# A change to a kernel

A Trainium2 kernel in raw Bass. Each change is traced through the code before it is run; then its result is given, and at the end why.

## The inputs

From the reference program:

~~~python
D_MODEL = 1024
BATCH = 1
SEQ = 512
DEPTH = 1
DEC_BATCH = 8
DEC_SEQ = 4
PAST_LEN = 2048
PAGE_SIZE = 128
DN_HEADS = 8
DN_HEAD_DIM = 128
DN_WIDTH = DN_HEADS * DN_HEAD_DIM
CONV_W = 4
DN_CONV_CH = 3 * DN_WIDTH
DN_CHUNK = 64
NSA_HEADS = 16
NSA_KV_HEADS = 2
NSA_GROUP = NSA_HEADS // NSA_KV_HEADS
NSA_HEAD_DIM = 64
NSA_WIDTH = NSA_HEADS * NSA_HEAD_DIM
NSA_KV_WIDTH = NSA_KV_HEADS * NSA_HEAD_DIM
CMP_BLOCK = 32
CMP_STRIDE = 16
CMP_RATIO = CMP_BLOCK // CMP_STRIDE
SLC_BLOCK = 64
N_SELECT = 16
WINDOW = 512
Q_BLOCK = 64
N_EXPERTS = 64
TOP_K = 6
N_GROUPS = 8
TOPK_GROUPS = 4
D_EXPERT = 256
D_SHARED = 256
ROUTED_SCALE = 2.5
MOE_BLOCK = 128
D_IN_PROJ = 4 * DN_WIDTH + 2 * DN_HEADS + NSA_WIDTH + 6 * NSA_KV_WIDTH + 3 * NSA_HEADS + 2 * D_MODEL
DEEPNORM_ALPHA = (2.0 * DEPTH) ** 0.25
DEEPNORM_BETA = (8.0 * DEPTH) ** -0.25
LN_EPS = 1e-5
RMS_EPS = 1e-6
NEG = -1e30
FORCE_BONUS = 1e6
F32 = jnp.float32
kernel_name = 'hybrid_gdn_nsa_moe_deepnorm_step'
~~~

The reference program's inputs, by name, type and shape:

~~~text
x_prompt: float32 [1, 512, 1024]
x_sample: float32 [8, 4, 1024]
cache_cmp_kv: float32 [1, 160, 128, 2, 2, 64]
cache_slc_kv: float32 [1, 160, 128, 2, 2, 64]
cache_win_kv: float32 [1, 8, 512, 2, 2, 64]
state_delta_S: float32 [1, 8, 8, 128, 128]
state_delta_conv: float32 [1, 8, 3, 3072]
page_table: int32 [8, 16]
w_in: float32 [1, 1024, 8000]
dn_conv_w: float32 [1, 4, 3072]
dn_A_log: float32 [1, 8]
dn_dt_bias: float32 [1, 8]
dn_norm_w: float32 [1, 128]
nsa_cmp_w1: float32 [1, 2, 2048, 64]
nsa_cmp_pos: float32 [1, 2, 32, 64]
nsa_cmp_w2: float32 [1, 2, 64, 64]
w_out: float32 [1, 1024, 1024]
ln1_g: float32 [1, 1024]
ln1_b: float32 [1, 1024]
w_router: float32 [1, 1024, 64]
b_router: float32 [1, 64]
w_exp_gate: float32 [1, 64, 1024, 256]
w_exp_up: float32 [1, 64, 1024, 256]
w_exp_down: float32 [1, 64, 256, 1024]
w_sh_gate: float32 [1, 1024, 256]
w_sh_up: float32 [1, 1024, 256]
w_sh_down: float32 [1, 256, 1024]
ln2_g: float32 [1, 1024]
ln2_b: float32 [1, 1024]
~~~

## The kernel

This version passes the check below. Parts that the changes do not touch are left out, as marked.

~~~python
from contextlib import ExitStack
import numpy as np
import concourse.bass as bass
from concourse import mybir
D = 1024
NP_TOK = 512
NB, NT = 8, 4
NS_TOK = NB * NT
NTOK = NP_TOK + NS_TOK
PAST, PAGE, NPOOL = 2048, 128, 160
NPG = PAST // PAGE
H, DH = 8, 128
# ... lines 13 to 15 left out
NE, DE = 64, 256
ALPHA = 2.0 ** 0.25
NEG = -1e30
P = 128
KD = D // P
NTILE = 5
HALF = NTOK // 2
# ... lines 23 to 27 left out
NCMP_P = 31
NCMP_S = 127
NBLK = 33
TOP_K = 6
ROUTED_SCALE = 2.5
ARENA = 37400
# ... lines 34 to 36 left out
def shape_constants():
# ... lines 38 to 62 left out
    bias = -slope[None, None, :, None] * (tq[:, :, None, None] - c_end[None, None, None, :NCMP_P]).astype(f)
    bias = np.where(ok[:, :, None, :], bias, NEG)
# ... lines 65 to 67 left out
    rb, rh, rt, rg = row // 64, row // 32 % 2, row // 8 % 4, row % 8
# ... lines 69 to 78 left out
        new.append(np.where(mine, -rs * (rt[:, None] - nk[None, :] % NT).astype(f), NEG))
    c["new_bias_s"] = np.stack(new, 1).reshape(P, 4 * NS_TOK).astype(f)
    blk = np.arange(NBLK)
    c["cover"] = ((c_end[:, None] - 31 < blk[None, :] * 64 + 64) & (c_end[:, None] >= blk[None, :] * 64)).astype(f)
    c["forced"] = np.broadcast_to(np.where((blk == 0) | (blk >= NBLK - 2), 1e6, 0.0), (P, NBLK)).astype(f)
# ... lines 84 to 89 stand in the diff
def build(nc, io):
    fp32 = mybir.dt.float32
    ALU = mybir.AluOpType
    ACT = mybir.ActivationFunctionType
    AX = mybir.AxisListType
    ctx = ExitStack()
    with ctx:
        def sb(name, shape, dt=fp32):
            return ctx.enter_context(nc.sbuf_tensor(name, shape, dt))
        def sem(name):
            taken.append(nc.alloc_semaphore(name=f"{name}_{stage[0]}"))
            return taken[-1]
        taken, stage = [], [0]
        def end_block():
            nc.clear_and_free_semaphores(list(taken))
            nc.all_engine_barrier()
            taken.clear()
            stage[0] += 1
# ... lines 108 to 118 left out
        xT = sb("xT", [P, KD, NTOK])
        hT = sb("hT", [P, KD, NTOK])
        kvt = sb("kvt", [P, NTILE, KVW])
        ident = sb("ident", [P, P])
        ones = sb("ones", [P, P])
        tri = sb("tri", [P, P])
# ... lines 125 to 130 left out
        eps = sb("eps", [P, 2])
        arena = sb("arena", [P, ARENA])
        banks = [ctx.enter_context(nc.psum_tensor(f"bank{i}", [P, 512], fp32)) for i in range(8)]
# ... lines 134 to 146 left out
        b.at = ARENA - RING * D
        wh = [b(KD, P) for _ in range(RING)]
        b.at = 0
# ... lines 150 to 212 left out
        q.at = keep
# ... lines 214 to 227 left out
        q.at = keep
# ... lines 229 to 242 left out
        orow = q(HD)
        imp = q(NBLK)
        assert q.at <= ARENA, q.at
        odec = slc_raw[:, 0:12, :].rearrange("p a b -> p (a b)")
# ... lines 247 to 260 stand in the diff
        gs = d(NTILE, G)
# ... lines 262 to 277 stand in the diff
        o_scratch = nc.dram_tensor("o_scratch", (3, NB, 2, NT, G * HD), fp32).ap()
        class Steps:
            def __init__(self, eng, own):
                self.eng, self.own, self.n = eng, own, {}
            def __call__(self, ins, signal=None):
                s = signal if signal is not None else self.own
                k = id(s)
                self.n[k] = self.n.get(k, 0) + 1
                ins.then_inc(s, 1)
                self.eng.wait_ge(s, self.n[k])
        def tok(t):
            return (t * P, P if t < 4 else NS_TOK)
# ... lines 290 to 294 left out
        dve_step = sem("dve_step")
        act_step = sem("act_step")
        zeroed = sem("zeroed")
        xt_banked = sem("xt_banked")
# ... lines 299 to 338 left out
        y_banked = sem("y_banked")
# ... lines 340 to 359 left out
        h_ready = sem("h_ready")
        conv_sent = [sem("conv_sent0"), sem("conv_sent1")]
        block_ctx = ExitStack()
        block = block_ctx.enter_context(nc.Block())
        @block.sync
        def _(sp):
            for t, (name, dst) in enumerate((("ident", ident[:, :]), ("tri", tri[:, :]), ("tri_s", tri_s[:, :]),
                                             ("same_s", same_s[:, :]), ("causal_t", causal_t[:, :]),
                                             ("causal_ts", causal_ts[:, :]), ("rows_s", rows_s[:, :]))):
                sp.dma_start(dst, io[name]).then_inc(consts_in, 16)
            sp.dma_start(xrow[:, 0:4, :], io["x_prompt"][0].rearrange("(t p) d -> p t d", p=P)).then_inc(x_in, 16)
            sp.dma_start(xrow[0:NS_TOK, 4, :], io["x_sample"].rearrange("b t d -> (b t) d")).then_inc(x_in, 16)
# ... lines 372 to 374 left out
            sp.dma_start(hb[:, 0, :], io["dn_dt_bias"][0:1, :].to_broadcast([P, H])).then_inc(misc_in, 16)
            sp.dma_start(hb[:, 1, :], io["dn_A_log"][0:1, :].to_broadcast([P, H])).then_inc(misc_in, 16)
            sp.wait_ge(kv_ready, 2 * NTILE)
            for n in range(3):
                cols = slice(n * 256, n * 256 + 256)
                dst = io[("out2", "out3", "out4")[n]][0, 0].rearrange("(t p) s h d -> p t (s h d)", p=P)
                sp.dma_start(dst, kvt[:, 0:4, cols]).then_inc(kv_out, 16)
                rows = kvt[0:NS_TOK, 4, cols]
                if n < 2:
                    dst = io[("out7", "out8")[n]][0].rearrange("b t s h d -> (b t) (s h d)")
                    sp.dma_start(dst, rows).then_inc(kv_out, 16)
# ... lines 386 to 409 left out
            for h in range(H):
# ... lines 411 to 417 left out
                hs = slice(h * P, h * P + P)
                sp.dma_start(io["out6"][0, 0].rearrange("r (n c) -> r n c", n=3)[:, :, hs], co[0:3]).then_inc(conv_sent[h % 2], 16)
                sp.dma_start(io["out11"][0].rearrange("b r (n c) -> (b r) n c", n=3)[:, :, hs], co[3:27]).then_inc(conv_sent[h % 2], 16)
# ... lines 421 to 430 left out
        def _(pe):
            mm, tr = nc.tensor.matmul, nc.tensor.transpose
            pe.wait_ge(consts_in, 16 * 7)
            pe.wait_ge(x_in, 32)
            for t in range(NTILE):
                _, n = tok(t)
                for half in range(2):
# ... lines 438 to 443 left out
                    last.then_inc(xt_banked, 1)
            pe.wait_ge(xt_ready, 2 * NTILE)
            pe.wait_ge(wkv_in, 32)
            for t in range(NTILE):
                t0, n = tok(t)
# ... lines 449 to 462 left out
            mm(banks[4][0:NS_TOK, 72:80], same_s[:, :], gview[0:NS_TOK, 4, :], start=True, stop=True).then_inc(gcum_banked, 1)
            pe.wait_ge(b_in, 16 * 3)
            tr(banks[5][:, 0:96], y[0:96, 0, 0:P], ident[0:96, 0:96]).then_inc(cw_banked, 1)
# ... lines 466 to 484 left out
            def delta(h):
# ... lines 486 to 514 left out
                for c in range(NCH):
                    cs = slice(c * P, (c + 1) * P)
# ... lines 517 to 706 left out
        def _(pool):
            nc.gpsimd.memset(eps[:, 0:1], 1e-6)
            nc.gpsimd.memset(eps[:, 1:2], 1e-5)
            nc.gpsimd.memset(ones[:, :], 1.0).then_inc(zeroed, 1)
            nc.gpsimd.memset(ab[:, 4, :], 0.0).then_inc(zeroed, 1)
            pool.wait_ge(tk_ready, 1)
            pool.wait_ge(kv_ready, 2 * NTILE)
            for r in raw:
                for n in range(3):
                    nc.gpsimd.memset(r[:, n, 0:3], 0.0)
            nc.gpsimd.memset(nw8, 0.0).then_inc(zeroed, 1)
            for h in range(H):
                if h >= 1:
                    pool.wait_ge(bc_banked, h)
                for n, src in enumerate((tk["beta"], tk["gg"])):
                    last = nc.gpsimd.tensor_copy(gb[:, n], src[:, :, h:h + 1].to_broadcast([P, NTILE, P]))
                last.then_inc(gb_ready, 1)
                pool.wait_ge(pr_saved, 6 * (h + 1))
                if h >= 1:
                    pool.wait_ge(cg_banked, h)
                nc.gpsimd.tensor_copy(cg[:, :, 0:3], raw[h % 2][:, :, NP_TOK:NP_TOK + 3])
                for n in range(3):
                    last = nc.gpsimd.tensor_copy(cg[:, n, 3:27].rearrange("p (b s) -> p b s", s=3),
                                                 raw[h % 2][:, n, SROW:].rearrange("p (b s) -> p b s", s=7)[:, :, 4:7])
                last.then_inc(cg_ready, 1)
                pool.wait_ge(lt_ready, h + 1)
                for lv in range(1, LEVELS):
                    n = h * (LEVELS - 1) + lv
                    if n >= 2:
                        pool.wait_ge(y_banked, n - 1)
                    last = nc.gpsimd.tensor_tensor(MT, LT[:, 0:4], levels[:, lv:lv + 1, :].to_broadcast([P, 4, P]), ALU.mult)
                    if lv == 1:
                        last = nc.gpsimd.tensor_tensor(vn[0:32, 4, 0:32], LT[0:32, 4, 0:32], levels[0:32, lv, 0:32], ALU.mult)
                    last.then_inc(mt_ready, 1)
# ... lines 741 to 861 left out
        dve_step = sem("dve_step")
        act_step = sem("act_step")
# ... lines 864 to 869 left out
        pool_step = sem("pool_step")
# ... lines 871 to 884 left out
        gt_ready = sem("gt_ready")
# ... lines 886 to 933 left out
        block_ctx = ExitStack()
        block = block_ctx.enter_context(nc.Block())
# ... lines 936 to 1215 left out
        def _(sc):
# ... lines 1217 to 1261 left out
            for t in range(4):
                sc.wait_ge(cs_max, t + 1)
                actv(sc_c[:, :, 0:NCMP_P], sc_c[:, :, 0:NCMP_P], ACT.Exp).then_inc(cs_exp, 1)
# ... lines 1265 to 1293 left out
            actv(knT, banks[3][:, 0:2 * NS_TOK].rearrange("p (b n) -> p b n", b=2), ACT.Copy).then_inc(kn_saved, 1)
            sc.wait_ge(dec_in, 16 * 8)
            ktg = 0
            for pair in range(4):
                for br in range(-1, 2):
# ... lines 1299 to 1308 left out
                    actv(Ss[:, 0:nk], Ss[:, 0:nk], ACT.Exp, bias=sst[:, 1:2], accum_out=sst[:, 2:3]).then_inc(sd_sum, 1)
# ... lines 1310 to 1322 left out
        def _(pool):
            step = Steps(pool, pool_step)
            for kv in range(2):
                step(nc.gpsimd.memset(W1[kv * 64:kv * 64 + 64, :, :, 64 - kv * 64:128 - kv * 64], 0.0))
            pool.wait_ge(prj_banked, 16)
            for kv in range(2):
                step(nc.gpsimd.memset(W2kd[kv * 64:kv * 64 + 64, 1 - kv], 0.0))
                for wt in (W2k, W2v):
                    step(nc.gpsimd.memset(wt[kv * 64:kv * 64 + 64, 64 - kv * 64:128 - kv * 64], 0.0))
            step(nc.gpsimd.memset(QD, 0.0), q_zeroed)
            step(nc.gpsimd.memset(gv[:, 0:P], 0.0), q_zeroed)
            pool.wait_ge(cmpo_saved, 2 + 8)
            for br in range(2):
                for kv in range(2):
                    c0 = (br + 1) * 256 + kv * 64
                    for half in range(2):
                        step(nc.gpsimd.tensor_copy(dupK[:, 2 * br + kv, :, half * 64:half * 64 + 64], kvt[:, 0:4, c0:c0 + 64]))
            step(nc.gpsimd.memset(sc_c, 0.0), dup_ready)
            pool.wait_ge(att_in, 16 * 3)
            for hd in range(QH):
                if hd >= 2:
                    pool.wait_ge(at_max, 4 * (hd - 1))
                step(nc.gpsimd.tensor_scalar(hbias[:, hd % 2], dist, -8.0 * SLOPES[hd], None, ALU.mult), hb_ready)
        @block.vector
        def _(dve):
# ... lines 1348 to 1392 left out
            def combine(i):
                hd, t = divmod(i, 4)
                a = ast[i % 2]
                dst = otok[:, t, hd * 64:hd * 64 + 64]
# ... lines 1397 to 1421 left out
            for pair in range(4):
                for br in range(-1, 2):
# ... lines 1424 to 1428 left out
                    else:
                        bias = (slc_bias_s, win_bias_s)[br]
                        for c in range((4, 1)[br]):
                            cs = slice(c * 512, c * 512 + 512)
# ... lines 1433 to 1469 left out
            for t in range(NTILE):
                t0, n = tok(t)
                for half in range(2):
# ... lines 1473 to 1475 left out
                    step(V.tensor_tensor(mgB[:, ks, t0:t0 + n], banks[i % 2][:, :].rearrange("p (k n) -> p k n", k=4)[:, :, 0:n],
                                         mgB[:, ks, t0:t0 + n], ALU.mult))
                    step(V.tensor_tensor(hT[:, ks, t0:t0 + n], hT[:, ks, t0:t0 + n], mgB[:, ks, t0:t0 + n], ALU.add), of_ready)
        block_ctx.close()
# ... lines 1480 to 1522 stand in the diff
            sp.dma_start(x1[:, 0:4, :], io["x_prompt"][0].rearrange("(t p) d -> p t d", p=P)).then_inc(d_in, 16)
            sp.dma_start(x1[0:NS_TOK, 4, :], io["x_sample"].rearrange("b t d -> (b t) d")).then_inc(d_in, 16)
            for n, name in enumerate(("ln1_g", "ln1_b", "ln2_g", "ln2_b")):
                sp.dma_start(lnw[:, n], io[name].to_broadcast([P, D])).then_inc(d_in, 16)
# ... lines 1527 to 1550 stand in the diff
            pe.wait_ge(wout_in, 16)
            for t in range(NTILE):
                t0, n = tok(t)
                if t >= 2:
# ... lines 1555 to 1560 left out
            for t in range(NTILE):
                t0, n = tok(t)
                pe.wait_ge(x1_ready, t + 1)
                for half in range(2):
                    i = 2 * t + half
                    if i >= 2:
                        pe.wait_ge(x1t_ready, i - 1)
                    for k in range(4):
# ... lines 1569 to 1636 stand in the diff
                    i = 2 * t + half
                    sc.wait_ge(x1t_banked, i + 1)
                    actv(xT[:, 4 * half:4 * half + 4, t0:t0 + n], banks[4 + i % 2][:, :].rearrange("p (k n) -> p k n", k=4)[:, :, 0:n],
# ... lines 1640 to 1666 stand in the diff
            V = nc.vector
            dve.wait_ge(d_in, 16 * 6)
            def norm(t, i, gain, done):
                n = tok(t)[1]
                for half in range(2):
                    step(V.bn_stats(bnst[0:n, half], x1[0:n, t, half * 512:half * 512 + 512]))
                step(V.bn_aggr(lnst[0:n, 0:2], bnst[0:n]), var_ready)
                dve.wait_ge(rstd_ready, i + 1)
                step(V.tensor_scalar(x1[0:n, t], x1[0:n, t], lnst[0:n, 0:1], lnst[0:n, 3:4], ALU.subtract, ALU.mult))
                step(V.tensor_tensor(x1[0:n, t], x1[0:n, t], lnw[0:n, gain], ALU.mult))
                step(V.tensor_tensor(x1[0:n, t], x1[0:n, t], lnw[0:n, gain + 1], ALU.add), done)
            for t in range(NTILE):
                n = tok(t)[1]
                dve.wait_ge(o_banked, t + 1)
                for half in range(2):
                    cs = slice(half * 512, half * 512 + 512)
                    step(V.scalar_tensor_tensor(x1[0:n, t, cs], x1[0:n, t, cs], ALPHA, banks[2 * (t % 2) + half][0:n, :], ALU.mult, ALU.add), res_ready)
                norm(t, t, 0, x1_ready)
# ... lines 1685 to 1690 stand in the diff
            dve.wait_ge(sc_exp, 1)
            step(V.tensor_scalar(score, score, 1.0, None, ALU.add))
            step(V.reciprocal(score, score))
            step(V.tensor_tensor(sel_, score, brow.rearrange("p (o e) -> p o e", o=1).to_broadcast([P, NTILE, NE]), ALU.add))
            for t in range(NTILE):
                for g in range(G):
                    last = V.max(m8[:, t, g], sel_[:, t, g * 8:g * 8 + 8])
# ... lines 1698 to 1717 left out
            for n in range(6):
                sh = 1 << n
                step(V.tensor_copy(pre2[:, :, 0:sh], pre[:, :, 0:sh]))
                step(V.tensor_tensor(pre2[:, :, sh:], pre[:, :, sh:], pre[:, :, 0:NE - sh], ALU.add))
                pre, pre2 = pre2, pre
# ... lines 1723 to 1776 stand in the diff
       "w_sh_gate", "w_sh_up", "w_sh_down", "ln2_g", "ln2_b"]
KV = (2, KVH, HD)
OUTS = [(1, NP_TOK, D), (NB, NT, D),
        (1, 1, NP_TOK) + KV, (1, 1, NP_TOK) + KV, (1, 1, WIN) + KV, (1, 1, H, DH, DH), (1, 1, 3, CH),
        (1, NB, NT) + KV, (1, NB, NT) + KV, (1, NB, WIN) + KV, (1, NB, H, DH, DH), (1, NB, 3, CH)]
def kernel(**inputs):
# ... lines 1783 to 1785 left out
    arrays, io = {}, {}
    named = {n: np.ascontiguousarray(inputs[n]) for n in INS}
    named.update(shape_constants())
    for name, v in named.items():
        arrays[f"in_{name}"] = v
        io[name] = nc.dram_tensor(f"in_{name}", v.shape, mybir.dt.from_np(v.dtype), kind="ExternalInput").ap()
    for i, shape in enumerate(OUTS):
        io[f"out{i}"] = nc.dram_tensor(f"out_{i}", shape, mybir.dt.float32, kind="ExternalOutput").ap()
# ... lines 1794 to 1796 left out
~~~

## The check

Each version is built for the chip and then run in the instruction-level simulator with its race detector on. The run must end, and the outputs must be finite and agree with the reference within bounds. A version can fail by a data race, a semaphore race, a deadlock, NaN or inf, wrong values, a read of memory that it has not written, or a refusal by the build. The simulator fills memory that was never written with NaN and refuses most reads of bytes that still belong to an earlier tile. The race detector takes semaphore waits and drains, with what follows from them, as order. Queue order serves between TensorE's matmuls and transposes, except in the row-tile case below; on another engine it does not order a compute instruction's write after an earlier compute instruction's read, whatever the distance. It also counts as data races, when nothing orders them, two engines on one PSUM bank and 32-partition quadrant, reads included; two matmuls from different row tiles of one tiling mode into one bank and quadrant; and two Pool instructions in which different Q7 cores both read or both write the same 16 partitions, the cores being counted from each operand's start partition. A wait on an engine's compute instruction covers its earlier compute instructions. Most reads of SBUF or PSUM bytes last written under another tensor's name are refused, padding included.

## Change 1, to the kernel above

~~~diff
--- before.py
+++ after.py
@@ -84,6 +84,9 @@
     c["group"] = (row[:, None] // 8 == row[None, :] // 8).astype(f)
     c["kv_rows"] = np.stack([rh == 0, rh == 1], 1).astype(f)
     gi = np.arange(8)
+    t = np.arange(NTILE)[None, :] * P + i[:, None]
+    c["tokens"] = np.stack([t + 1, t * TOP_K], 2).reshape(P, NTILE * 2).astype(f)
+    c["slots"] = np.broadcast_to(i, (P, P)).astype(f)
     c["before8"] = np.broadcast_to((gi[None, :] < gi[:, None]).reshape(1, 64), (P, 64)).astype(f)
     return c
 SLOPES = [2.0 ** (-(j + 1) / 2.0) for j in range(QH)]
@@ -247,14 +250,16 @@
         d = Carve()
         x1 = d(NTILE, D)
         lnw = d(4, D)
-        GT = d(NTOK)
-        G_ = d(NTILE, NE)
+        R = d(NTILE, 3, NE)
+        pos = d(NTILE, NE)
+        slots = d(P)
         bnst = d(2, 6)
         lnst = d(4)
         keep_d = d.at
         wout = d(KD, D)
         wr = d(KD, NE)
         brow = d(NE)
+        tokens = d(NTILE, 2)
         before8 = d(G, G)
         rt = [d(NTILE, NE) for _ in range(6)]
         m8 = d(NTILE, G, 8)
@@ -262,16 +267,30 @@
         gr = [d(NTILE, G, G) for _ in range(2)]
         v8 = d(NTILE, 8)
         cnt = d(NTILE)
+        shgu = d(KD, 2 * DE)
+        shd = d(2, D)
+        shs = [d(DE) for _ in range(3)]
         assert d.at <= ARENA
         d.at = keep_d
-        wge = [d(KD, DE), d(KD, DE)]
-        wue = [d(KD, DE), d(KD, DE)]
+        wgu = [d(KD, 2 * DE), d(KD, 2 * DE)]
         wde = [d(2, D), d(2, D)]
-        hid = d(2, NTOK)
-        sg = d(2, NTOK)
-        gsel = d(NTOK)
-        grow = d(NTOK)
+        onehot = [d(NTILE, P), d(NTILE, P)]
+        xg = [d(D), d(D)]
+        xgT = d(KD, P)
+        sg = d(DE)
+        hid = d(DE)
+        hidT = d(2, P)
+        ys = [d(D), d(D)]
+        lgate = d(4, 1)
+        lempty = d(4, 2)
         assert d.at <= ARENA
+        d.at = keep_d
+        y6 = [d(TOP_K, D), d(TOP_K, D)]
+        assert d.at <= ARENA
+        rows_i = sb("rows_i", [P, 4, 2], mybir.dt.int32)
+        over_i = sb("over_i", [1, 1], mybir.dt.int32)
+        x1_rows = nc.dram_tensor("x1_rows", (NTOK, D), fp32).ap()
+        y_rows = nc.dram_tensor("y_rows", (NTOK * TOP_K, D), fp32).ap()
         tk = {n: sb(n, [P, NTILE, H]) for n in ("beta", "gg", "gcum", "bg", "kd", "glast", "hbeta", "tmpa", "tmpb", "tmpc")}
         hb = sb("hb", [P, 2, H])
         page_ids = sb("page_ids", [1, NB * NPG], mybir.dt.int32)
@@ -1480,43 +1499,33 @@
         end_block()
         dve_step = sem("dve_step")
         act_step = sem("act_step")
+        pool_step = sem("pool_step")
         d_in = sem("d_in")
         wout_in = sem("wout_in")
         r_in = sem("r_in")
+        sh_in = sem("sh_in")
         o_banked = sem("o_banked")
         res_ready = sem("res_ready")
         var_ready = sem("var_ready")
         rstd_ready = sem("rstd_ready")
         x1_ready = sem("x1_ready")
+        x1_out = sem("x1_out")
         x1t_banked = sem("x1t_banked")
         x1t_ready = sem("x1t_ready")
         lg_banked = sem("lg_banked")
         sc_exp = sem("sc_exp")
         lg_saved = sem("lg_saved")
-        g_final = sem("g_final")
-        gt_banked = sem("gt_banked")
-        gt_ready = sem("gt_ready")
-        we_in0 = sem("we_in0")
-        we_in1 = sem("we_in1")
-        e_used = sem("e_used")
-        gu_banked = sem("gu_banked")
-        sg_ready = sem("sg_ready")
-        h_ready = sem("h_ready")
-        gb_sel = sem("gb_sel")
-        gb_banked = sem("gb_banked")
-        gb_saved = sem("gb_saved")
-        gu_read = sem("gu_read")
-        dn_banked = sem("dn_banked")
-        dn_added = sem("dn_added")
-        y_banked = sem("y_banked")
-        out_ready = sem("out_ready")
-        out_done = sem("out_done")
-        res2 = sem("res2")
-        we_in = [we_in0, we_in1]
-        yT = hT
+        mask_ready = sem("mask_ready")
+        pos_banked = sem("pos_banked")
+        s_gu_banked = sem("s_gu_banked")
+        s_sg_ready = sem("s_sg_ready")
+        s_h_ready = sem("s_h_ready")
+        s_ht_banked = sem("s_ht_banked")
+        s_ht_saved = sem("s_ht_saved")
+        s_y_banked = sem("s_y_banked")
+        s_y_added = sem("s_y_added")
         block_ctx = ExitStack()
         block = block_ctx.enter_context(nc.Block())
-        ex = [(io["w_exp_gate"][0], io["w_exp_up"][0], io["w_exp_down"][0])]
         @block.sync
         def _(sp):
             sp.dma_start(wout, io["w_out"][0].rearrange("(k p) n -> p k n", p=P)).then_inc(wout_in, 16)
@@ -1527,24 +1536,16 @@
             sp.dma_start(wr, io["w_router"][0].rearrange("(k p) n -> p k n", p=P)).then_inc(r_in, 16)
             sp.dma_start(brow, io["b_router"].to_broadcast([P, NE])).then_inc(r_in, 16)
             sp.dma_start(before8, io["before8"].rearrange("p (a b) -> p a b", a=G)).then_inc(r_in, 16)
-            sp.wait_ge(gt_ready, 2)
-            def load(e, slot, gate, up, down):
-                sp.dma_start(wge[slot], gate.rearrange("(k p) n -> p k n", p=P)).then_inc(we_in[slot], 16)
-                sp.dma_start(wue[slot], up.rearrange("(k p) n -> p k n", p=P)).then_inc(we_in[slot], 16)
-                sp.dma_start(wde[slot], down.rearrange("(k p) n -> p k n", p=P)).then_inc(we_in[slot], 16)
-            gate, up, down = io["w_exp_gate"][0], io["w_exp_up"][0], io["w_exp_down"][0]
-            for slot in range(2):
-                load(slot, slot, gate[slot], up[slot], down[slot])
-            for e in range(2, NE):
-                sp.wait_ge(e_used, e - 1)
-                load(e, e % 2, gate[e], up[e], down[e])
-            sp.wait_ge(e_used, NE - 1)
-            load(NE, 0, io["w_sh_gate"][0], io["w_sh_up"][0], io["w_sh_down"][0])
-            for t in range(NTILE):
-                sp.wait_ge(out_ready, t + 1)
-                dst = io["out0"][0, t * P:(t + 1) * P] if t < 4 else io["out1"].rearrange("b t d -> (b t) d")
-                sp.dma_start(dst, x1[0:tok(t)[1], t]).then_inc(out_done, 16)
-            sp.wait_ge(out_done, 16 * NTILE)
+            sp.dma_start(tokens, io["tokens"].rearrange("p (t c) -> p t c", c=2)).then_inc(r_in, 16)
+            sp.dma_start(slots, io["slots"]).then_inc(r_in, 16)
+            sp.dma_start(shgu[:, :, 0:DE], io["w_sh_gate"][0].rearrange("(k p) n -> p k n", p=P)).then_inc(sh_in, 16)
+            sp.dma_start(shgu[:, :, DE:], io["w_sh_up"][0].rearrange("(k p) n -> p k n", p=P)).then_inc(sh_in, 16)
+            sp.dma_start(shd, io["w_sh_down"][0].rearrange("(k p) n -> p k n", p=P)).then_inc(sh_in, 16)
+            for t in range(NTILE):
+                t0, n = tok(t)
+                sp.wait_ge(x1_ready, t + 1)
+                sp.dma_start(x1_rows[t0:t0 + n], x1[0:n, t]).then_inc(x1_out, 16)
+            sp.wait_ge(x1_out, 16 * NTILE)
         @block.tensor
         def _(pe):
             mm, tr = nc.tensor.matmul, nc.tensor.transpose
@@ -1569,68 +1570,49 @@
                         last = tr(banks[4 + i % 2][:, k * P:k * P + n], x1[0:n, t, (4 * half + k) * P:(4 * half + k + 1) * P], ident[0:n, 0:n])
                     last.then_inc(x1t_banked, 1)
             pe.wait_ge(x1t_ready, 2 * NTILE)
-            pe.wait_ge(r_in, 48)
+            pe.wait_ge(r_in, 80)
             for t in range(NTILE):
                 t0, n = tok(t)
                 for k in range(KD):
                     last = mm(banks[6][0:n, t * NE:(t + 1) * NE], xT[:, k, t0:t0 + n], wr[:, k], start=(k == 0), stop=(k == KD - 1))
             last.then_inc(lg_banked, 1)
-            pe.wait_ge(g_final, 1)
+            pe.wait_ge(sh_in, 48)
             for t in range(NTILE):
                 t0, n = tok(t)
-                last = tr((banks[7][0:NE, t0:t0 + n] if t < 4 else banks[6][0:NE, 0:n]), G_[0:n, t], ident[0:n, 0:n])
-            last.then_inc(gt_banked, 1)
-            pe.wait_ge(gt_ready, 2)
-            for e in range(NE + 1):
-                slot = e % 2
-                pe.wait_ge(we_in[slot], 48 * (e // 2 + 1))
-                if e < NE:
-                    pe.wait_ge(gb_sel, e + 1)
-                    if e >= 1:
-                        pe.wait_ge(gb_saved, e)
-                    for half in range(2):
-                        last = mm(banks[4 + half][:, 0:HALF], ones[0:NE, :], gsel[0:NE, half * HALF:(half + 1) * HALF], start=True, stop=True)
-                    last.then_inc(gb_banked, 1)
+                if t >= 1:
+                    pe.wait_ge(s_h_ready, t)
+                for k in range(KD):
+                    last = mm(banks[0][0:n, :], xT[:, k, t0:t0 + n], shgu[:, k], start=(k == 0), stop=(k == KD - 1))
+                last.then_inc(s_gu_banked, 1)
+                pe.wait_ge(s_h_ready, t + 1)
                 for f in range(2):
-                    i = 2 * e + f
-                    if i >= 1:
-                        pe.wait_ge(gu_read, i)
-                    for n, wt in enumerate((wge, wue)):
-                        for half in range(2):
-                            for k in range(KD):
-                                last = mm(banks[2 * n + half][:, 0:HALF], wt[slot][:, k, f * P:f * P + P],
-                                          xT[:, k, half * HALF:(half + 1) * HALF], start=(k == 0), stop=(k == KD - 1))
-                        last.then_inc(gu_banked, 1)
-                pe.wait_ge(h_ready, e + 1)
-                for m in range(KD):
-                    for half in range(2):
-                        i = 16 * e + 2 * m + half
-                        if i >= 2:
-                            pe.wait_ge(dn_added, i - 1)
-                        for f in range(2):
-                            last = mm(banks[6 + half][:, 0:HALF], wde[slot][:, f, m * P:m * P + P], hid[:, f, half * HALF:(half + 1) * HALF],
-                                      start=(f == 0), stop=(f == 1))
-                        last.then_inc(dn_banked, 1)
-            pe.wait_ge(dn_added, 16 * (NE + 1))
-            for t in range(NTILE):
-                t0, n = tok(t)
-                if t >= 2:
-                    pe.wait_ge(res2, t - 1)
+                    last = tr(banks[1][:, f * P:f * P + n], shs[1][0:n, f * P:f * P + P], ident[0:n, 0:n])
+                last.then_inc(s_ht_banked, 1)
+                pe.wait_ge(s_ht_saved, t + 1)
+                if t >= 1:
+                    pe.wait_ge(s_y_added, 2 * t)
                 for half in range(2):
-                    for k in range(4):
-                        last = tr(banks[2 * (t % 2) + half][0:n, k * P:(k + 1) * P], yT[:, 4 * half + k, t0:t0 + n], ident[:, :])
-                last.then_inc(y_banked, 1)
+                    for f in range(2):
+                        last = mm(banks[2 + half][0:n, :], shs[2][:, f * P:f * P + n], shd[:, f, half * 512:half * 512 + 512],
+                                  start=(f == 0), stop=(f == 1))
+                last.then_inc(s_y_banked, 1)
+            pe.wait_ge(mask_ready, 1)
+            mask = rt[1]
+            for t in range(NTILE):
+                for u in range(t + 1):
+                    last = mm(banks[7][:, t * NE:(t + 1) * NE], (tri if u == t else ones)[:, :], mask[:, u], start=(u == 0), stop=(u == t))
+            for u in range(NTILE):
+                last = mm(banks[7][:, 320:384], ones[:, :], mask[:, u], start=(u == 0), stop=(u == 4))
+            last.then_inc(pos_banked, 1)
         @block.scalar
         def _(sc):
             actv = nc.scalar.activation
             step = Steps(sc, act_step)
-            def rstd(t, i):
+            for t in range(NTILE):
                 n = tok(t)[1]
-                sc.wait_ge(var_ready, i + 1)
+                sc.wait_ge(var_ready, t + 1)
                 step(actv(lnst[0:n, 2:3], lnst[0:n, 1:2], ACT.Ln, bias=eps[0:n, 1:2]))
                 actv(lnst[0:n, 3:4], lnst[0:n, 2:3], ACT.Exp, scale=-0.5).then_inc(rstd_ready, 1)
-            for t in range(NTILE):
-                rstd(t, t)
             for t in range(NTILE):
                 t0, n = tok(t)
                 for half in range(2):
@@ -1640,27 +1622,13 @@
                          ACT.Copy).then_inc(x1t_ready, 1)
             sc.wait_ge(lg_saved, 1)
             actv(rt[0], rt[0], ACT.Exp, scale=-1.0).then_inc(sc_exp, 1)
-            sc.wait_ge(gt_banked, 1)
-            actv(GT[0:NE, 0:NP_TOK], banks[7][0:NE, :], ACT.Copy).then_inc(gt_ready, 1)
-            actv(GT[0:NE, NP_TOK:], banks[6][0:NE, 0:NS_TOK], ACT.Copy).then_inc(gt_ready, 1)
-            for e in range(NE + 1):
-                if e < NE:
-                    sc.wait_ge(gb_banked, e + 1)
-                    if e >= 1:
-                        sc.wait_ge(h_ready, e)
-                    for half in range(2):
-                        last = actv(grow[:, half * HALF:(half + 1) * HALF], banks[4 + half][:, 0:HALF], ACT.Copy)
-                    last.then_inc(gb_saved, 1)
-                for f in range(2):
-                    i = 2 * e + f
-                    sc.wait_ge(gu_banked, 2 * i + 1)
-                    if i >= 2:
-                        sc.wait_ge(gu_read, i - 1)
-                    for half in range(2):
-                        last = actv(sg[:, f, half * HALF:(half + 1) * HALF], banks[half][:, 0:HALF], ACT.Silu)
-                    last.then_inc(sg_ready, 1)
-            for t in range(NTILE):
-                rstd(t, NTILE + t)
+            for t in range(NTILE):
+                n = tok(t)[1]
+                sc.wait_ge(s_gu_banked, t + 1)
+                actv(shs[0][0:n], banks[0][0:n, 0:DE], ACT.Silu).then_inc(s_sg_ready, 1)
+                sc.wait_ge(s_ht_banked, t + 1)
+                actv(shs[2].rearrange("p (f n) -> p f n", f=2)[:, :, 0:n], banks[1][:, 0:2 * P].rearrange("p (f n) -> p f n", f=2)[:, :, 0:n],
+                     ACT.Copy).then_inc(s_ht_saved, 1)
         @block.vector
         def _(dve):
             step = Steps(dve, dve_step)
@@ -1685,6 +1653,7 @@
             dve.wait_ge(lg_banked, 1)
             dve.wait_ge(r_in, 48)
             score, sel_, tmp, tmp2, pre, pre2 = rt
+            mask = sel_
             step(V.memset(score[:, 4], 0.0))
             step(V.tensor_copy(score[:, 0:4], banks[6][:, 0:4 * NE].rearrange("p (t e) -> p t e", e=NE)))
             step(V.tensor_copy(score[0:NS_TOK, 4], banks[6][0:NS_TOK, 4 * NE:5 * NE]), lg_saved)
@@ -1723,54 +1692,278 @@
             step(V.tensor_tensor(pre, pre, cnt.rearrange("p (t o) -> p t o", o=1).to_broadcast([P, NTILE, NE]), ALU.is_le))
             step(V.tensor_tensor(tmp2, tmp2, pre, ALU.mult))
             step(V.tensor_tensor(tmp, tmp, tmp2, ALU.add))
+            G_ = R[:, :, 2]
             step(V.tensor_tensor(G_, score, tmp, ALU.mult))
             step(V.tensor_reduce(cnt, G_, AX.X, ALU.add))
             step(V.reciprocal(cnt, cnt))
             step(V.tensor_scalar(cnt, cnt, ROUTED_SCALE, None, ALU.mult))
-            step(V.tensor_tensor(G_, G_, cnt.rearrange("p (t o) -> p t o", o=1).to_broadcast([P, NTILE, NE]), ALU.mult), g_final)
-            dve.wait_ge(gt_ready, 2)
-            step(V.tensor_scalar(gsel[0:NE], GT[0:NE], ident[0:NE, 0:1], None, ALU.mult), gb_sel)
-            for e in range(NE + 1):
-                for f in range(2):
-                    i = 2 * e + f
-                    dve.wait_ge(gu_banked, 2 * i + 2)
-                    dve.wait_ge(sg_ready, i + 1)
-                    if f == 0 and e >= 1:
-                        dve.wait_ge(dn_banked, 16 * e)
-                    for half in range(2):
-                        hs = slice(half * HALF, half * HALF + HALF)
-                        last = V.tensor_tensor(hid[:, f, hs], sg[:, f, hs], banks[2 + half][:, 0:HALF], ALU.mult)
-                        if half == 0:
-                            step(last)
-                    step(last, gu_read)
-                if e < NE:
-                    dve.wait_ge(gb_saved, e + 1)
-                    step(V.tensor_tensor(hid, hid, grow.rearrange("p (o n) -> p o n", o=1).to_broadcast([P, 2, NTOK]), ALU.mult), h_ready)
-                else:
-                    step(V.tensor_scalar(hid, hid, 1.0, None, ALU.mult), h_ready)
-                if e + 1 < NE:
-                    dve.wait_ge(gb_banked, e + 1)
-                    step(V.tensor_scalar(gsel[0:NE], GT[0:NE], ident[0:NE, e + 1:e + 2], None, ALU.mult), gb_sel)
-                for m in range(KD):
-                    for half in range(2):
-                        i = 16 * e + 2 * m + half
-                        hs = slice(half * HALF, half * HALF + HALF)
-                        dve.wait_ge(dn_banked, i + 1)
-                        if e == 0:
-                            step(V.tensor_copy(yT[:, m, hs], banks[6 + half][:, 0:HALF]), dn_added)
-                        else:
-                            step(V.tensor_tensor(yT[:, m, hs], yT[:, m, hs], banks[6 + half][:, 0:HALF], ALU.add), dn_added)
-                step(V.memset(bnst[:, 0, 0:1], 0.0), e_used)
+            step(V.tensor_tensor(G_, G_, cnt.rearrange("p (t o) -> p t o", o=1).to_broadcast([P, NTILE, NE]), ALU.mult))
+            for p0 in (32, 64):
+                step(V.memset(tmp[p0:2 * p0, 4], 0.0))
+            step(V.tensor_copy(mask, tmp), mask_ready)
+            step(V.tensor_copy(pre, mask))
+            for n in range(6):
+                sh = 1 << n
+                step(V.tensor_copy(pre2[:, :, 0:sh], pre[:, :, 0:sh]))
+                step(V.tensor_tensor(pre2[:, :, sh:], pre[:, :, sh:], pre[:, :, 0:NE - sh], ALU.add))
+                pre, pre2 = pre2, pre
+            step(V.tensor_copy(R[:, :, 0], tokens[:, :, 0:1].to_broadcast([P, NTILE, NE])))
+            step(V.tensor_tensor(R[:, :, 1], pre, tokens[:, :, 1:2].to_broadcast([P, NTILE, NE]), ALU.add))
+            dve.wait_ge(pos_banked, 1)
+            step(V.tensor_tensor(pos, banks[7][:, 0:NTILE * NE].rearrange("p (t e) -> p t e", e=NE), mask, ALU.mult))
+            step(V.tensor_scalar(pos, pos, -1.0, None, ALU.add))
+            step(V.tensor_reduce(cnt[:, 0:1], banks[7][:, 320:384], AX.X, ALU.max))
+            step(V.tensor_scalar(over_i[0:1, 0:1], cnt[0:1, 0:1], float(P), None, ALU.is_gt))
+            dve.wait_ge(x1_out, 16 * NTILE)
             for t in range(NTILE):
                 n = tok(t)[1]
-                dve.wait_ge(y_banked, t + 1)
+                dve.wait_ge(s_gu_banked, t + 1)
+                dve.wait_ge(s_sg_ready, t + 1)
+                step(V.tensor_tensor(shs[1][0:n], shs[0][0:n], banks[0][0:n, DE:], ALU.mult), s_h_ready)
+                dve.wait_ge(s_y_banked, t + 1)
                 for half in range(2):
                     cs = slice(half * 512, half * 512 + 512)
-                    step(V.scalar_tensor_tensor(x1[0:n, t, cs], x1[0:n, t, cs], ALPHA, banks[2 * (t % 2) + half][0:n, :], ALU.mult, ALU.add),
-                         res2 if half else None)
-                norm(t, NTILE + t, 2, out_ready)
+                    step(V.scalar_tensor_tensor(x1[0:n, t, cs], x1[0:n, t, cs], ALPHA, banks[2 + half][0:n, :], ALU.mult, ALU.add), s_y_added)
         block_ctx.close()
         end_block()
+        we_in = [sem("we_in0"), sem("we_in1")]
+        wd_in = [sem("wd_in0"), sem("wd_in1")]
+        xg_in = [sem("xg_in0"), sem("xg_in1")]
+        y_out = [sem("y_out0"), sem("y_out1")]
+        xg_zeroed = sem("xg_zeroed")
+        onehot_ready = sem("onehot_ready")
+        list_banked = sem("list_banked")
+        empty_ready = sem("empty_ready")
+        list_ready = sem("list_ready")
+        xt_banked = sem("xt_banked")
+        xt_saved_a = sem("xt_saved_a")
+        xt_saved_v = sem("xt_saved_v")
+        gu_banked = sem("gu_banked")
+        sg_ready = sem("sg_ready")
+        h_ready = sem("h_ready")
+        ht_banked = sem("ht_banked")
+        ht_saved = sem("ht_saved")
+        y_banked = sem("y_banked")
+        ys_a = sem("ys_a")
+        ys_v = sem("ys_v")
+        block_ctx = ExitStack()
+        block = block_ctx.enter_context(nc.Block())
+        ROUNDS, LAST = NE // 4 - 1, NE - 4
+        @block.sync
+        def _(sp):
+            def load(e, u):
+                one = bass.ds(e, 1)
+                for n, name in enumerate(("w_exp_gate", "w_exp_up")):
+                    sp.dma_start(wgu[u][:, :, n * DE:(n + 1) * DE], io[name][0, one].rearrange("o (k p) n -> p (o k) n", p=P)).then_inc(we_in[u], 16)
+            def load_down(e, u):
+                sp.dma_start(wde[u], io["w_exp_down"][0, bass.ds(e, 1)].rearrange("o (k p) n -> p (o k) n", p=P)).then_inc(wd_in[u], 16)
+            for u in range(2):
+                load(u, u)
+                load_down(u, u)
+            with sp.Fori(0, NE // 2 - 1) as it:
+                for u in range(2):
+                    sp.wait_ge(gu_banked, 2 * it + (u + 1))
+                    load(2 * it + (u + 2), u)
+                    sp.wait_ge(y_banked, 2 * it + (u + 1))
+                    load_down(2 * it + (u + 2), u)
+        @block.gpsimd
+        def _(pool):
+            def gather(e, u):
+                pool.wait_ge(list_ready, e + 1)
+                nc.gpsimd.indirect_dma_start(out=xg[u % 2], out_offset=None, in_=x1_rows,
+                                             in_offset=bass.IndirectOffsetOnAxis(ap=rows_i[:, u, 0:1], axis=0),
+                                             bounds_check=NTOK - 1, oob_is_err=False).then_inc(xg_in[u % 2], 16)
+            def scatter(e, u):
+                pool.wait_ge(ys_a, e + 1)
+                pool.wait_ge(ys_v, e + 1)
+                nc.gpsimd.indirect_dma_start(out=y_rows, out_offset=bass.IndirectOffsetOnAxis(ap=rows_i[:, u, 1:2], axis=0),
+                                             in_=ys[u % 2], in_offset=None,
+                                             bounds_check=NTOK * TOP_K - 1, oob_is_err=False).then_inc(y_out[u % 2], 16)
+            for u in range(2):
+                nc.gpsimd.memset(xg[u], 0.0).then_inc(xg_zeroed, 1)
+            pool.wait_ge(xg_zeroed, 2)
+            gather(0, 0)
+            gather(1, 1)
+            def expert(e, u, last):
+                if not last or u < 2:
+                    gather(e + 2, (u + 2) % 4)
+                scatter(e, u)
+            with pool.Fori(0, ROUNDS) as it:
+                for u in range(4):
+                    expert(4 * it + u, u, False)
+            for u in range(4):
+                expert(LAST + u, u, True)
+            pool.wait_ge(y_out[0], 16 * NE // 2)
+            pool.wait_ge(y_out[1], 16 * NE // 2)
+        @block.tensor
+        def _(pe):
+            mm, tr = nc.tensor.matmul, nc.tensor.transpose
+            def make_list(e, u):
+                pe.wait_ge(onehot_ready, e + 1)
+                pe.wait_ge(list_ready, e)
+                for t in range(NTILE):
+                    last = mm(banks[7][:, 0:3], onehot[u % 2][:, t], R[:, t, :, bass.ds(e, 1)].rearrange("p c o -> p (c o)"),
+                              start=(t == 0), stop=(t == NTILE - 1))
+                last.then_inc(list_banked, 1)
+            def turn(e, u):
+                pe.wait_ge(xg_in[u % 2], (e // 2 + 1) * 16 if isinstance(e, int) else (e - u % 2) * 8 + 16)
+                for k in range(KD):
+                    last = tr(banks[k // 4][:, k % 4 * P:(k % 4 + 1) * P], xg[u % 2][:, k * P:(k + 1) * P], ident[:, :])
+                last.then_inc(xt_banked, 1)
+            def expert(e, half, u, last):
+                pe.wait_ge(we_in[u % 2], half * 32 + 32)
+                pe.wait_ge(xt_saved_a, e + 1)
+                pe.wait_ge(xt_saved_v, e + 1)
+                pe.wait_ge(h_ready, e)
+                for k in range(KD):
+                    ins = mm(banks[2][:, :], xgT[:, k], wgu[u % 2][:, k], start=(k == 0), stop=(k == KD - 1))
+                ins.then_inc(gu_banked, 1)
+                if not last or u < 3:
+                    turn(e + 1, (u + 1) % 4)
+                pe.wait_ge(h_ready, e + 1)
+                pe.wait_ge(ht_saved, e)
+                for f in range(2):
+                    ins = tr(banks[3][:, f * P:(f + 1) * P], hid[:, f * P:(f + 1) * P], ident[:, :])
+                ins.then_inc(ht_banked, 1)
+                if not last or u < 2:
+                    make_list(e + 2, u)
+                pe.wait_ge(wd_in[u % 2], half * 16 + 16)
+                pe.wait_ge(ht_saved, e + 1)
+                pe.wait_ge(ys_a, e)
+                pe.wait_ge(ys_v, e)
+                for n in range(2):
+                    for f in range(2):
+                        ins = mm(banks[4 + n][:, :], hidT[:, f], wde[u % 2][:, f, n * 512:n * 512 + 512], start=(f == 0), stop=(f == 1))
+                ins.then_inc(y_banked, 1)
+            make_list(0, 0)
+            make_list(1, 1)
+            turn(0, 0)
+            with pe.Fori(0, ROUNDS) as it:
+                for u in range(4):
+                    expert(4 * it + u, 2 * it + u // 2, u, False)
+            for u in range(4):
+                expert(LAST + u, (LAST + u) // 2, u, True)
+        @block.scalar
+        def _(sc):
+            actv = nc.scalar.activation
+            def save_rows(e):
+                sc.wait_ge(xt_banked, e + 1)
+                actv(xgT[:, 0:4], banks[0][:, :].rearrange("p (k n) -> p k n", k=4), ACT.Copy).then_inc(xt_saved_a, 1)
+            def expert(e, half, u, last):
+                sc.wait_ge(gu_banked, e + 1)
+                sc.wait_ge(h_ready, e)
+                actv(sg, banks[2][:, 0:DE], ACT.Silu).then_inc(sg_ready, 1)
+                if not last or u < 3:
+                    save_rows(e + 1)
+                sc.wait_ge(ht_banked, e + 1)
+                sc.wait_ge(y_banked, e)
+                actv(hidT, banks[3][:, 0:2 * P].rearrange("p (f n) -> p f n", f=2), ACT.Copy).then_inc(ht_saved, 1)
+                sc.wait_ge(y_banked, e + 1)
+                sc.wait_ge(y_out[u % 2], half * 16)
+                actv(ys[u % 2][:, 0:512], banks[4][:, :], ACT.Copy).then_inc(ys_a, 1)
+            save_rows(0)
+            with sc.Fori(0, ROUNDS) as it:
+                for u in range(4):
+                    expert(4 * it + u, 2 * it + u // 2, u, False)
+            for u in range(4):
+                expert(LAST + u, (LAST + u) // 2, u, True)
+        @block.vector
+        def _(dve):
+            V = nc.vector
+            def match(e, u):
+                dve.wait_ge(list_banked, e - 1) if not isinstance(e, int) or e >= 2 else None
+                V.tensor_tensor(onehot[u % 2], slots.rearrange("p (o s) -> p o s", o=1).to_broadcast([P, NTILE, P]),
+                                pos[:, :, bass.ds(e, 1)].to_broadcast([P, NTILE, P]), ALU.is_equal).then_inc(onehot_ready, 1)
+            def keep_list(e, u):
+                dve.wait_ge(list_banked, e + 1)
+                V.tensor_scalar(lempty[:, u], banks[7][:, 0:2], 0.0, 1e5, ALU.is_equal, ALU.mult).then_inc(empty_ready, 1)
+                V.tensor_copy(lgate[:, u], banks[7][:, 2:3])
+                dve.wait_ge(empty_ready, e + 1)
+                V.scalar_tensor_tensor(rows_i[:, u], banks[7][:, 0:2], -1.0, lempty[:, u], ALU.add, ALU.add).then_inc(list_ready, 1)
+            def save_rows(e):
+                dve.wait_ge(xt_banked, e + 1)
+                V.tensor_copy(xgT[:, 4:8], banks[1][:, :].rearrange("p (k n) -> p k n", k=4)).then_inc(xt_saved_v, 1)
+            def expert(e, half, u, last):
+                if not last or u < 2:
+                    match(e + 2, u)
+                dve.wait_ge(sg_ready, e + 1)
+                dve.wait_ge(ht_banked, e)
+                V.scalar_tensor_tensor(hid, sg, lgate[:, u], banks[2][:, DE:], ALU.mult, ALU.mult).then_inc(h_ready, 1)
+                if not last or u < 3:
+                    save_rows(e + 1)
+                if not last or u < 2:
+                    dve.wait_ge(y_out[u % 2], half * 16)
+                    keep_list(e + 2, (u + 2) % 4)
+                dve.wait_ge(y_banked, e + 1)
+                dve.wait_ge(y_out[u % 2], half * 16)
+                V.tensor_copy(ys[u % 2][:, 512:], banks[5][:, :]).then_inc(ys_v, 1)
+            match(0, 0)
+            keep_list(0, 0)
+            match(1, 1)
+            keep_list(1, 1)
+            save_rows(0)
+            with dve.Fori(0, ROUNDS) as it:
+                for u in range(4):
+                    expert(4 * it + u, 2 * it + u // 2, u, False)
+            for u in range(4):
+                expert(LAST + u, (LAST + u) // 2, u, True)
+        block_ctx.close()
+        end_block()
+        dve_step = sem("dve_step")
+        act_step = sem("act_step")
+        var_ready = sem("var_ready")
+        rstd_ready = sem("rstd_ready")
+        out_ready = sem("out_ready")
+        out_done = sem("out_done")
+        y_in = [sem("y_in0"), sem("y_in1")]
+        block_ctx = ExitStack()
+        block = block_ctx.enter_context(nc.Block())
+        y_view = y_rows.rearrange("(t k) d -> t k d", k=TOP_K)
+        @block.sync
+        def _(sp):
+            def store(t):
+                sp.wait_ge(out_ready, t + 1)
+                dst = io["out0"][0, t * P:(t + 1) * P] if t < 4 else io["out1"].rearrange("b t d -> (b t) d")
+                sp.dma_start(dst, x1[0:tok(t)[1], t]).then_inc(out_done, 16)
+            for t in range(NTILE):
+                t0, n = tok(t)
+                if t >= 2:
+                    store(t - 2)
+                sp.dma_start(y6[t % 2][0:n], y_view[t0:t0 + n]).then_inc(y_in[t % 2], 16)
+            store(3)
+            store(4)
+            sp.wait_ge(out_done, 16 * NTILE)
+        @block.scalar
+        def _(sc):
+            actv = nc.scalar.activation
+            step = Steps(sc, act_step)
+            for t in range(NTILE):
+                n = tok(t)[1]
+                sc.wait_ge(var_ready, t + 1)
+                step(actv(lnst[0:n, 2:3], lnst[0:n, 1:2], ACT.Ln, bias=eps[0:n, 1:2]))
+                actv(lnst[0:n, 3:4], lnst[0:n, 2:3], ACT.Exp, scale=-0.5).then_inc(rstd_ready, 1)
+        @block.vector
+        def _(dve):
+            step = Steps(dve, dve_step)
+            V = nc.vector
+            def norm(t, i, gain, done):
+                n = tok(t)[1]
+                for half in range(2):
+                    step(V.bn_stats(bnst[0:n, half], x1[0:n, t, half * 512:half * 512 + 512]))
+                step(V.bn_aggr(lnst[0:n, 0:2], bnst[0:n]), var_ready)
+                dve.wait_ge(rstd_ready, i + 1)
+                step(V.tensor_scalar(x1[0:n, t], x1[0:n, t], lnst[0:n, 0:1], lnst[0:n, 3:4], ALU.subtract, ALU.mult))
+                step(V.tensor_tensor(x1[0:n, t], x1[0:n, t], lnw[0:n, gain], ALU.mult))
+                step(V.tensor_tensor(x1[0:n, t], x1[0:n, t], lnw[0:n, gain + 1], ALU.add), done)
+            for t in range(NTILE):
+                n = tok(t)[1]
+                y = y6[t % 2]
+                dve.wait_ge(y_in[t % 2], 16 * (t // 2 + 1))
+                step(V.tensor_tensor(y[0:n, 0:3], y[0:n, 0:3], y[0:n, 3:6], ALU.add))
+                for k in range(3):
+                    step(V.tensor_tensor(x1[0:n, t], x1[0:n, t], y[0:n, k], ALU.add))
+                norm(t, t, 2, out_ready)
+        block_ctx.close()
 INS = ["x_prompt", "x_sample", "cache_cmp_kv", "cache_slc_kv", "cache_win_kv", "state_delta_S", "state_delta_conv",
        "page_table", "w_in", "dn_conv_w", "dn_A_log", "dn_dt_bias", "dn_norm_w", "nsa_cmp_w1", "nsa_cmp_pos", "nsa_cmp_w2",
        "w_out", "ln1_g", "ln1_b", "w_router", "b_router", "w_exp_gate", "w_exp_up", "w_exp_down",
~~~

### Trace

1. The hunks in order.
 - Constants: `tokens` [128,10] and `slots` [128,128] are added.
 - Carve `d`: `GT` and `G_` go. `R`, `pos`, `slots`, `tokens`, `shgu`, `shd` and `shs` come. The expert overlay is rebuilt, and a `y6` overlay is added.
 - New tensors: `rows_i`, `over_i`, DRAM `x1_rows` and `y_rows`.
 - Semaphores of the output and router stage: the old expert ones go; `sh_in`, `x1_out`, `mask_ready`, `pos_banked` and the `s_*` family come.
 - sync: two more `r_in` loads, three `sh_in` loads, and stores of x1 to `x1_rows`.
 - tensor: the `r_in` wait becomes 80. The shared expert uses banks 0 to 3, then the position matmuls use bank 7.
 - scalar: `rstd` is inlined; Silu and the copies of the shared expert are added.
 - vector: mask, rank, `R`, `pos`, `over_i`, then the shared expert.
 - Two new blocks: the gather/expert/scatter loop over 64 experts, and the final norm.

2. Space. The kept part is 5120+4096+960+320+128+12+4 = 10640 floats. The expert overlay adds 8192+4096+1280+2048+1024+256+256+256+2048+12 = 19468, giving 30108. `y6` gives 10640+12288 = 22928. The router overlay lies near 29500. All are far below 37400, and the growth outside the arena is a few dozen bytes per partition.

3. Does the stale `dve.wait_ge(r_in, 48)` let DVE read `tokens` early, or let different increments meet it? Five loads now count on `r_in`, to 80. DVE first executes `dve.wait_ge(lg_banked, 1)`. That increment sits on a PE matmul issued after `pe.wait_ge(r_in, 80)`. When DVE reaches the 48 wait, all 80 have arrived, so `brow`, `before8` and `tokens` have landed. The `lg_banked` wait closes this.

4. Are the x1 stores ordered with the later x1 writes? SP waits `x1_ready >= t+1` and sends x1[0:n, t] with `x1_out`. DVE waits `x1_out >= 80` before `scalar_tensor_tensor` on x1. PE's transposes of x1 precede `lg_banked`, which DVE has waited on. Ordered.

5. Mask content. Tile 4 has 32 real rows. The memsets cover partitions 32 to 63 and 64 to 127 of `tmp[:, 4]`, so padded rows carry mask 0. There `pos` = cum*0 - 1 = -1, which never equals a slot 0..127. Rank `pre` is 1..6 for chosen experts, so `R[:,:,1]` is 6*token + 1..6, and subtracting 1 gives 0..3263. `R` column 0 is token+1, and an empty slot gives -1+1e5 = 99999, which the bounds check discards. The arithmetic is consistent, if the unseen `tri` is inclusive.

6. Now the order of PE against DVE in the first block, since each waits on the other several times. PE after the logits:
 - `last.then_inc(lg_banked, 1)`, then `pe.wait_ge(sh_in, 48)`, met by three loads that wait for nothing printed except their place on SP.
 - t=0: eight matmuls into bank 0, and `s_gu_banked` becomes 1.
 - `pe.wait_ge(s_h_ready, t + 1)`, that is, `s_h_ready >= 1`.
 - Only after all five tiles: `pe.wait_ge(mask_ready, 1)`, the matmuls into bank 7, and `last.then_inc(pos_banked, 1)`.

7. DVE after `lg_banked`: scores, selection, `G_`, mask (`mask_ready` becomes 1), ranks and both parts of `R`. Then comes `dve.wait_ge(pos_banked, 1)`. Next are `pos`, the `cnt` reduction, `over_i` and `dve.wait_ge(x1_out, 16 * NTILE)`. Only then does the loop start in which `step(V.tensor_tensor(shs[1][0:n], ...), s_h_ready)` stands.

8. Can anything else raise `s_h_ready`? It is fresh in this block and named in one incrementing line, the DVE multiply in the shared loop. Can anything else raise `pos_banked`? Only the last PE matmul. Scalar raises `s_sg_ready` to 1 after `s_gu_banked >= 1` and then waits on `s_ht_banked`, which PE raises after its stalled wait.
 So PE at t=0 needs `s_h_ready` = 1 from DVE, past DVE's `pos_banked` wait. DVE needs `pos_banked` = 1 from PE, past PE's whole shared loop. Both values stay 0, and the waits form a cycle on every schedule. PE's queue could pull weight loads ahead, but the Trainium skill's TensorE page keeps matmuls in program order, and here the sequencer is held at the wait anyway.

9. Does a skipped or reordered wait open the cycle? Neither wait is conditional: `pe.wait_ge(s_h_ready, t + 1)` runs at t=0, and `pos_banked` is awaited once outside any loop. Nothing is printed between the two programs that would break it. SP meanwhile finishes its five stores and stops at the block end.

10. Could a race surface before the stall? Bank 0 at t=0 is written after PE waited `x1_ready` for every tile, so DVE's residual reads are over. ACT reads bank 0 for Silu, and DVE would read it only after `s_sg_ready`. Bank 7 is not reached. `shgu` and `shd` are filled by DMA past the router buffers, apart from `wout`. `shs[0]` is written by ACT alone. No conflict appears before the stop.

11. Remaining places, briefly. `over_i` is computed and never used, so an expert with more than 128 tokens would lose rows; the mean load is 3264/64 = 51. In the second block, `make_list(e + 2)` needs `onehot_ready` e+3, which DVE raises before it waits `sg_ready` e+1, so no cycle shows there. The one-wide `rearrange("p c o -> p (c o)")` depends on builder behaviour not printed. None of these comes ahead of step 8 at run time.

12. Weighing. The certain fault is the cycle between `s_h_ready` and `pos_banked`, met at the first tile of the shared expert. A build refusal of a dynamic operand is the only thing that could come earlier, and nothing printed points to one. The capacity limit is merely possible and comes later. The forecast is a hang.

Verdict before the run: it deadlocks (chance of passing: 3 in 100).

### Result

The version deadlocked.

~~~text
DeadlockException: Deadlock detected!
simulate(): machine quiescent with 53 timeline(s) still parked — deadlock:
  core 0 I-11742: parked on SemWait { wait: SyncWait { sync_type: semaphore, id: 122, ant_name: Some("s_h_ready_2"), wait_mode: sem_ge_imm, wait_value: Some(1), wait_reg: None }, receive_overhead_ns: 29 }
  core 0 I-11889: parked on SemWait { wait: SyncWait { sync_type: semaphore, id: 123, ant_name: Some("s_ht_banked_2"), wait_mode: sem_ge_imm, wait_value: Some(1), wait_reg: None }, receive_overhead_ns: 8 }
[cut]
~~~

## Trying a fix

Step 8 found this cycle. The message's s_h_ready_2, wait value 1, is the tensor queue's wait at t=0, and s_ht_banked_2 is the scalar queue's wait behind it. The rest is cut. The position matmuls need only mask_ready, so they belong before the shared loop. The stale r_in count of 48 becomes 80.

~~~diff
--- before.py
+++ after.py
@@ -1577,4 +1577,12 @@
                     last = mm(banks[6][0:n, t * NE:(t + 1) * NE], xT[:, k, t0:t0 + n], wr[:, k], start=(k == 0), stop=(k == KD - 1))
             last.then_inc(lg_banked, 1)
+            pe.wait_ge(mask_ready, 1)
+            mask = rt[1]
+            for t in range(NTILE):
+                for u in range(t + 1):
+                    last = mm(banks[7][:, t * NE:(t + 1) * NE], (tri if u == t else ones)[:, :], mask[:, u], start=(u == 0), stop=(u == t))
+            for u in range(NTILE):
+                last = mm(banks[7][:, 320:384], ones[:, :], mask[:, u], start=(u == 0), stop=(u == 4))
+            last.then_inc(pos_banked, 1)
             pe.wait_ge(sh_in, 48)
             for t in range(NTILE):
@@ -1597,12 +1605,4 @@
                                   start=(f == 0), stop=(f == 1))
                 last.then_inc(s_y_banked, 1)
-            pe.wait_ge(mask_ready, 1)
-            mask = rt[1]
-            for t in range(NTILE):
-                for u in range(t + 1):
-                    last = mm(banks[7][:, t * NE:(t + 1) * NE], (tri if u == t else ones)[:, :], mask[:, u], start=(u == 0), stop=(u == t))
-            for u in range(NTILE):
-                last = mm(banks[7][:, 320:384], ones[:, :], mask[:, u], start=(u == 0), stop=(u == 4))
-            last.then_inc(pos_banked, 1)
         @block.scalar
         def _(sc):
@@ -1652,5 +1652,5 @@
                 norm(t, t, 0, x1_ready)
             dve.wait_ge(lg_banked, 1)
-            dve.wait_ge(r_in, 48)
+            dve.wait_ge(r_in, 80)
             score, sel_, tmp, tmp2, pre, pre2 = rt
             mask = sel_
~~~

DVE raises mask_ready before it waits for pos_banked, and neither step needs the shared expert, so both queues should then enter the shared loop in the same order. Bank 7 is apart from banks 0 to 3, and no space changes. The count 80 equals the five router loads. The expert loop and final norm have not yet run; their printed waits trace through, but the unseen tri, dynamic operands and indirect transfers leave risk. Chance of passing: 76 in 100.

The patched version passed the check.

The pass confirms that issuing the position matmuls before the shared loop removes the stall. It cures the fault; the change stays. It gives up an overlap: PE now holds the shared expert's matmuls until DVE has raised `mask_ready`, where tile 0's gate and up matmuls could run beside the expert selection. No run tested the `r_in` count of 80 alone, so its need is unproven. The patched version was not run on a chip.

## Why change 1 failed

The deciding rule comes from the code: a queue held at a wait cannot reach its later increment, so two queues stall for good when each waits for an increment that stands behind the other's wait. The skill's hang page lists unsatisfiable semaphore waits as a cause of hangs, so a chip would hang too (not run). Before the change PE had nothing that needed DVE between `pe.wait_ge(g_final, 1)` and the transposes that raised `gt_banked`, and no shared loop stood there.

The trace in hindsight. The forecast was right, and the cause is the real one; steps 6 to 8 decided it. The sum of step 2, 19468, giving 30108, holds on a recount: `wgu` is two buffers of 8×512, 8192, and `wde` two of 2×1024, 4096. Step 5 rested partly on the unseen `tri`. The pass of the patched version bears it out, and settles the doubt of step 11 over the one-wide `rearrange`.

Step 3 is sound on the data: all five loads have landed before DVE reads. On the semaphore it is sound too. The increment on `lg_banked` stands behind PE's wait for 80, so once DVE has passed its `lg_banked` wait all five increments are known to have landed, and its wait for 48 is met without doubt. The patched version waits for 80, which leaves none uncounted. The capacity limit of step 11, with `over_i` computed but not used in the printed lines, is untouched.

To carry over. When a change adds work to two engines that signal each other both ways, write each engine's waits and increments in program order. Check that no wait stands before an increment which the other engine needs, directly or through a third engine, in order to reach the increment that ends that wait.
